# A change to a kernel

A Trainium2 kernel in raw Bass. Each change is traced through the code before it is run; then its result is given, and at the end why.

## The inputs

From the reference program:

~~~python
D_MODEL = 1024
BATCH = 1
SEQ = 128
DEPTH = 2
DEC_BATCH = 1
DEC_SEQ = 256
PAST_LEN = 128
GRID_W = 64
EPS = 1e-6
CONV_CH = 512
CONV_WIDTH = 31
N_Q_HEADS = 8
N_KV_HEADS = 2
Q_PER_KV = N_Q_HEADS // N_KV_HEADS
HEAD_DIM = 128
Q_BLOCK = 128
ROPE_THETA = 10000.0
ATTN_WIDTH = N_Q_HEADS * HEAD_DIM
KV_WIDTH = N_KV_HEADS * HEAD_DIM
IN0_WIDTH = 2 * CONV_CH + ATTN_WIDTH + 2 * KV_WIDTH
OUT0_WIDTH = CONV_CH + ATTN_WIDTH
SPLIT0 = [CONV_CH, 2 * CONV_CH, 2 * CONV_CH + ATTN_WIDTH, 2 * CONV_CH + ATTN_WIDTH + KV_WIDTH]
RET_HEADS = 8
RET_DK = 128
RET_DV = 256
RET_CHUNK = 128
RET_QK_WIDTH = RET_HEADS * RET_DK
RET_V_WIDTH = RET_HEADS * RET_DV
IN1_WIDTH = 2 * RET_QK_WIDTH + 3 * RET_V_WIDTH
SPLIT1 = [RET_QK_WIDTH, 2 * RET_QK_WIDTH, 2 * RET_QK_WIDTH + RET_V_WIDTH, 2 * RET_QK_WIDTH + 2 * RET_V_WIDTH]
N_GROUPS = 4
EXPERTS_PER_GROUP = 4
N_EXPERTS = N_GROUPS * EXPERTS_PER_GROUP
EXPERT_FF = 512
TOP_K = 2
~~~

The reference program's inputs, by name, type and shape:

~~~text
x_prompt: float32 [1, 128, 1024]
x_sample: float32 [1, 256, 1024]
cache_k0: float32 [1, 2, 128, 128]
cache_v0: float32 [1, 2, 128, 128]
state_ret_fwd1: float32 [1, 8, 128, 256]
state_ret_bwd1: float32 [1, 8, 128, 256]
c: float32 [1, 1024]
c_ctx: float32 [1024]
norm_mix_g0: float32 [1024]
mod_w0: float32 [1024, 6144]
mod_b0: float32 [6144]
in_w0: float32 [1024, 2560]
conv_w0: float32 [31, 512]
conv_b0: float32 [512]
conv_norm_g0: float32 [512]
conv_norm_b0: float32 [512]
q_norm_g0: float32 [128]
k_norm_g0: float32 [128]
out_w0: float32 [1536, 1024]
norm_ffn_g0: float32 [1024]
moe_grp_w0: float32 [1024, 4]
moe_grp_b0: float32 [4]
moe_rtr_w0: float32 [4, 1024, 4]
moe_rtr_b0: float32 [4, 4]
moe_w_gate0: float32 [16, 1024, 512]
moe_w_up0: float32 [16, 1024, 512]
moe_w_down0: float32 [16, 512, 1024]
norm_mix_g1: float32 [1024]
mod_w1: float32 [1024, 6144]
mod_b1: float32 [6144]
in_w1: float32 [1024, 8192]
ret_decay_fwd1: float32 [8]
ret_decay_bwd1: float32 [8]
out_w1: float32 [2048, 1024]
norm_ffn_g1: float32 [1024]
moe_grp_w1: float32 [1024, 4]
moe_grp_b1: float32 [4]
moe_rtr_w1: float32 [4, 1024, 4]
moe_rtr_b1: float32 [4, 4]
moe_w_gate1: float32 [16, 1024, 512]
moe_w_up1: float32 [16, 1024, 512]
moe_w_down1: float32 [16, 512, 1024]
final_norm_g: float32 [1024]
~~~

## The kernel

This version passes the check below. Parts that the changes do not touch are left out, as marked.

~~~python
from contextlib import ExitStack
import numpy as np
import concourse.bass as bass
from concourse import mybir
F32 = mybir.dt.float32
I32 = mybir.dt.int32
U32 = mybir.dt.uint32
ALU = mybir.AluOpType
ACT = mybir.ActivationFunctionType
AX = mybir.AxisListType.X
P = 128
D = 1024
KD = D // P
TT = 3
NT = TT * P
SLOT = 4096
NRING = 6
NSLOT = 8
LOW = 9100
CONV = 512
CB = CONV // P
TAPS = 31
PAD = TAPS // 2
MODW, MODS = 2048, 4
CTX0 = PAD
LAT0 = PAD + P + PAD + PAD
APAD = LAT0 + 2 * P + PAD
CVN = APAD - 2 * PAD
TOKCOL = [CTX0 - PAD, LAT0 - PAD, LAT0 - PAD + P]
QH, KH, HD = 8, 2, 128
HQK = QH + KH
QPK = QH // KH
RH, DK, DV = 8, 128, 256
NG, EG, NE = 4, 4, 16
PAIRS = NE // 2
FF = 512
CAP = 64
UNITS = NT // CAP
MORE = 10
DIRECT = PAIRS - 2
YROWS = (DIRECT + MORE) * P
EPS = 1e-6
BIG = 1e30
C_ID, C_ONE, C_IOTA, C_UPPER = 0, 128, 256, 320
C_DF, C_DB, C_MF, C_MB = 448, 576, 704, 832
C_COS, C_SIN = 960, 1216
C_SEL8, C_IOTA4, C_POS, C_EPS, C_SEL20 = 1472, 1480, 1484, 1488, 1490
C_TOK, C_E64, C_STEP, C_TRI = 1510, 1513, 1529, 1534
C_ALL = 1598
V_MODB, V_NG, V_CB, V_CNG, V_CNB, V_CW, V_COND = 0, 96, 128, 132, 136, 140, 264
V_RW, V_RB, V_DEC, V_QKG = 280, 600, 640, 656
V_ALL = 912
STEP_CHUNK = {"q": 0, "k": 2, "v": 4, "f": 8, "b": 12}
def plan_retention():
    def jobs(*steps):
        return [("job", s, t) for s in steps for t in range(TT)]
    def outs(j, a, b):
        return [("out", j, i) for i in range(a, b)]
    e = jobs("q0", "k0") + [("gate", 0, 0)] + jobs("v0") + [("turn", 0, 0)] + jobs("f0", "b0")
    f = jobs("v1", "f1", "b1")
    e += [("A", 0, 0)] + f[0:2] + [("B", 0, 0)] + f[2:4] + [("A", 1, 0)] + f[4:6] + [("C", 0, 0)] + f[6:7]
    e += [("B", 1, 0)] + f[7:9]
    f = jobs("v2", "f2", "b2")
    e += [("A", 2, 0)] + [("C", 1, 0)] + outs(0, 0, 6) + [("B", 2, 0)] + f[0:2] + [("A", 3, 0)] + f[2:4]
    e += [("C", 2, 0)] + f[4:5] + [("B", 3, 0)] + f[5:9] + [("C", 3, 0)]
    e += jobs("q1", "k1") + [("turn", 1, 0)]
    v, f = jobs("v3"), jobs("f3", "b3")
    e += [("A", 4, 0)] + outs(1, 0, 3) + [("B", 4, 0)] + outs(1, 3, 6) + [("A", 5, 0)] + v[0:1] + [("C", 4, 0)]
    e += v[1:2] + [("B", 5, 0)] + v[2:3] + [("A", 6, 0)] + f[0:1] + [("C", 5, 0)] + f[1:3] + [("B", 6, 0)]
    e += outs(2, 0, 3) + f[3:5] + [("A", 7, 0)] + f[5:6] + outs(2, 3, 6) + [("C", 6, 0)]
    e += [("B", 7, 0)] + [("half", 3, i) for i in range(3)] + [("C", 7, 0)] + outs(3, 0, 6)
    return e
RET = plan_retention()
STREAM, PLACE = [], []
MOE_SLOTS = ((2, 3, 6, 7, 4, 0, 5, 1), (4, 6, 2, 3, 0, 5, 7, 1))
LANDING = 6 * DIRECT - 2
TERMS, SUMS = 1, 2
HALF = 256
def moe_slots(order):
    n = len(order)
    return [order[(c if c < LANDING + n else c + 1) % n] for c in range(6 * PAIRS)]
def plan_stream():
    def put(kind, layer, chunks, slots):
        for i, c in enumerate(chunks):
            STREAM.append((kind, layer, c))
            PLACE.append(slots[i % len(slots)])
    first = [("mod", 0, c) for c in range(4)] + [("in", 0, 0), ("in", 0, 1)]
    for c in range(2, 5):
        first += [("in", 0, c)] + [("mod", 0, 3 * c - 2 + i) for i in range(TT) if 3 * c - 2 + i < 12]
    first += [("mod", 1, c) for c in range(12)] + [("out", 0, c) for c in (1, 2, 0)]
    for n, (kind, layer, c) in enumerate(first):
        put(kind, layer, [c], [n % 5])
    put("moe", 0, range(6 * PAIRS), moe_slots(MOE_SLOTS[0]))
    seen = []
    for kind, step, _ in RET:
        key = ("in", 1, step) if kind == "job" else ("out", 1, step) if kind == "out" else None
        if key and key not in seen:
            seen.append(key)
    for n, (kind, layer, c) in enumerate(seen):
        put(kind, layer, [c], [TERMS if n == len(seen) - 1 else (3, 0)[n % 2]])
    put("moe", 1, range(6 * PAIRS), moe_slots(MOE_SLOTS[1]))
plan_stream()
INDEX = {key: i for i, key in enumerate(STREAM)}
USES = [sum(PLACE[j] == PLACE[i] for j in range(i)) for i in range(len(STREAM))]
BEFORE = [max([j for j in range(i) if PLACE[j] == PLACE[i]], default=None) for i in range(len(STREAM))]
JOBS = {}
for _c, _k in ((0, CB), (1, CB), (2, TT), (3, TT), (4, TT)):
    for _t in range(_k):
        JOBS[(0, _c, _t)] = len(JOBS) + 1
for _kind, _s, _t in RET:
    if _kind == "job":
        JOBS[(1, _s, _t)] = len(JOBS) + 1
JOBS0 = 2 * CB + 3 * TT
MOD_BANK, MOD_COLS = (6, 1), (5, 0)
FIRST_BANKS = ((4, 0, 1), (7, 2, 3))
GLU_BANK = ((6, 1, 2, 3), (0, 4, 5, 7))
SECOND_BANKS = ((5, 6), (3, 4), (7, 5))
BACK = ((0, 0), (1, 0), (0, 1), (2, 0), (1, 1), (2, 1))
BACK_BANK = ((2, 3, 4, 7, 5, 6), (2, 3, 4, 7, 0, 1))
STEPS = ((4, 4, 1), (5, 4, 4))
def turn_bank(s, t, half):
    if s == 0:
        return FIRST_BANKS[half][t]
    return SECOND_BANKS[t][half] if s == 2 else 4 + 2 * (t % 2) + half
def unit_counts(l, p):
    n, d = (UNITS - 1) * (PAIRS * l + p), (UNITS - 1) * (2 * l + max(p - DIRECT, 0))
    return [n * STEPS[0][i] + d * (STEPS[1][i] - STEPS[0][i]) for i in range(3)] + [n - d, UNITS * (PAIRS * l + p)]
PLAIN = ("q0",)
STEPS1 = [st for kind, st, t in RET if kind == "job" and t == 0 and st not in PLAIN]
PAIR_NO = {st: n for n, st in enumerate(STEPS1)}
def bank_uses(ev):
    kind, st, t = ev
    if kind == "job" and st in PAIR_NO and t:
        return [("prod", st, 0), ("prod", st, 1)] if t == 1 else [("prod", st, 2)]
    return [ev] if kind in ("job", "out") else []
JOB_EVENTS = [e for e in RET if e[0] == "job"]
OUT_EVENTS = [e for e in RET if e[0] == "out"]
SHARED = [use for e in RET for use in bank_uses(e)]
ROPES = [e for e in JOB_EVENTS if e[1][0] in "qk" and e[2] > 0]
UNTIL = {e: n for n, e in enumerate(SHARED)}
COPIED = [e for e in JOB_EVENTS if e[2] == 0 or e[1] in PLAIN or (e[1][0] in "fb" and e[2] == 2)]
COPY_NO = {e: n + 1 for n, e in enumerate(COPIED)}
OUT_NO = {e: n + 1 for n, e in enumerate(OUT_EVENTS)}
ROPE_NO = {e: n + 1 for n, e in enumerate(ROPES)}
ROPED = {e: sum(r in RET[:RET.index(e)] for r in ROPES) for e in OUT_EVENTS}
LAST_JOB = JOBS[(1,) + JOB_EVENTS[-1][1:]]
def backbone_kernel(nc, x_in, cst, par, fgain, cache_k, cache_v, st_in, mod_w, in_w, out_w, w_gate,
                    w_up, w_down, y_out, new_k, new_v, st_out):
    with ExitStack() as ctx:
        def sb(name, shape, dt=F32):
            return ctx.enter_context(nc.sbuf_tensor(name, shape, dt))[:]
        def sem(name):
            return ctx.enter_context(nc.semaphore(name))
        PS = ctx.enter_context(nc.psum_tensor("PS", [P, 8, 512], F32))
# ... lines 155 to 158 left out
        C = sb("C", [P, C_ALL])
        V = sb("V", [P, V_ALL])
# ... lines 161 to 168 left out
        AREA = LOW + 2 * SLOT
# ... lines 170 to 175 left out
        def slot(i):
            if i < NRING:
                return ring[:, i * SLOT:(i + 1) * SLOT]
            o = LOW + (i - NRING) * SLOT
            return area[:, o:o + SLOT]
        def cutter(*areas):
            left = [[a, 0, n] for a, n in areas]
            def take(*shape):
                n = int(np.prod(shape))
                a = next(a for a in left if a[1] + n <= a[2])
                v = a[0][:, a[1]:a[1] + n]
                a[1] += n
                if len(shape) == 1:
                    return v
                names = "abcd"[:len(shape)]
                return v.rearrange(f"p ({' '.join(names)}) -> p {' '.join(names)}", **dict(zip(names, shape)))
            return take
        hd = [nc.dram_tensor(f"hd{l}", [NT, D], F32).ap() for l in range(2)]
        yd = nc.dram_tensor("yd", [YROWS + (UNITS - 1) * P, D], F32).ap()
# ... lines 195 to 212 left out
        ygate = [ysb, y_ov]
        back = [slot(MOE_SLOTS[l][LANDING % NSLOT]).rearrange("p (a b) -> p a b", a=4) for l in range(2)]
        y1, y2 = ([[back[l][:, c, :], back[l][:, 2 + c, :], G[:, c, :]] for l in range(2)] for c in range(2))
        fg = slot(MOE_SLOTS[1][1])[:, 0:D]
        a0 = cutter((area, AREA))
        apad, cv, tmp2 = a0(CB, APAD), a0(CB, CVN), a0(2, HQK, HD)
# ... lines 219 to 232 left out
        sg1, v1 = [s45(2, TT, 512)], [s45(TT, 512)]
        k1T, q1T = s45(4, NT), s45(4, NT)
        s6, s7 = cutter((slot(6), SLOT)), cutter((slot(7), SLOT))
        term = slot(TERMS).rearrange("p (a k n) -> p a k n", a=4, k=4)
        hsum = slot(SUMS)[:, 0:4 * 512].rearrange("p (a k n) -> p a k n", a=4, k=4)
        products = slot(SUMS)[:, 4 * 512:5 * 512]
        masks, ktok, kd = s6(RH, 2, P), s6(TT, 512), s6(4, P)
        v1.append(s7(TT, 512))
        st0, st1, smask = s7(2, 2, DV), s7(2, DV), s7(2, TT, P)
        a1 = cutter((area, LOW))
        yr, dec = a1(TT, 2, DV), a1(5, 2 * RH)
        a1(1776 - TT * 2 * DV - 10 * RH)
        sg1.append(a1(2, TT, 512))
        mixT, mix, stout, rtmp = a1(4, NT), a1(TT, DV), a1(2, DV), a1(2, 512)
        qtok = yr.rearrange("p a b c -> p a (b c)")
        smask_v = smask.rearrange("p a b c -> p (a b c)").rearrange("p (a b) -> p a b", a=TT)
        diag_1 = sg1[1].rearrange("p a b c -> p (a b c)")[:, 0:2 * D].rearrange("p (c k j) -> p c k j", c=2, k=KD)
        diags = [diag_0, diag_f, diag_1, diag_f]
# ... lines 251 to 282 left out
        dec_ready, mask_exp, mask_ready, job_copied, rope_done, turn_mm, turn_copied = map(sem, (
            "dec_ready", "mask_exp", "mask_ready", "job_copied", "rope_done", "turn_mm", "turn_copied"))
        kd_ready, rA_mm, smask_ready, st1_ready, rB_mm, yr_ready, yr_sq, yr_rms, mix_ready = map(sem, (
            "kd_ready", "rA_mm", "smask_ready", "st1_ready", "rB_mm", "yr_ready", "yr_sq", "yr_rms", "mix_ready"))
        mixT_mm, mixT_copied, stout_ready, state_out = map(sem, ("mixT_mm", "mixT_copied", "stout_ready", "state_out"))
# ... lines 288 to 290 left out
        def target(step):
            part = int(step[1])
            dst = sg1[part % 2][:, "fb".index(step[0]), :, :] if step[0] in "fb" else {
                "q": qtok, "k": ktok, "v": v1[part % 2]}[step[0]]
            return dst.rearrange("p a b -> p (a b)")
        def need(eng, s, value):
            if not isinstance(value, int) or value > 0:
                eng.wait_ge(s, value)
        def cols(t):
            return slice(t * P, (t + 1) * P)
        def cnd(t):
            return 0 if t == 0 else 1
        def arrived(eng, i):
            eng.wait_ge(ring_loaded[PLACE[i]], 16 * (USES[i] + 1))
        def wslot(i):
            kind, _, c = STREAM[i]
            wide = kind == "out" or (kind == "moe" and c % 6 >= 4)
            return slot(PLACE[i]).rearrange("p (k n) -> p k n", n=MODW if kind == "mod" else D if wide else 512)
# ... lines 309 to 323 left out
        def _(sp):
            def fill(i, src):
                sp.dma_start(slot(PLACE[i]), src).then_inc(ring_loaded[PLACE[i]], 16)
            def free(i):
                if BEFORE[i] is not None:
                    released(sp, BEFORE[i])
            def expert(l, c):
                return (w_gate, w_up, w_down)[c % 6 // 2][l][c // 6 * 2 + c % 2]
            def kept(l, k):
# ... lines 333 to 344 left out
                elif l == 1 and k == 6:
                    sp.wait_ge(rA_mm, 3 * RH)
                    sp.wait_ge(smask_ready, RH)
                    sp.wait_ge(kd_ready, RH)
                elif l == 1 and k > 4:
                    sp.wait_ge(rB_mm, TT * RH)
                    sp.wait_ge(yr_sq, RH)
            sp.dma_start(V[:, :], par).then_inc(par_loaded, 16)
            sp.dma_start(C[:, :], cst).then_inc(par_loaded, 16)
# ... lines 354 to 380 left out
        def _(pe):
            def modulation(l, chunks):
                def columns(g):
                    pe.wait_ge(mod_copied, g + 1)
                    for i in range(4):
                        o = ((g % 3) * 4 + i) * 8
                        mm = pe.matmul(PS[:, MOD_COLS[l], o:o + 8], modrow[:, g % 2, i * P:(i + 1) * P],
                                       C[:, C_SEL8:C_SEL8 + 8], start=True, stop=True)
                    mm.then_inc(mod_col_mm, 1)
# ... lines 390 to 405 left out
            def norm_turn(s):
                if s == 1:
                    pe.wait_ge(x_ready, TT)
                for t in range(TT):
                    turn_tile(s, t)
                if s:
                    pe.wait_ge(hT_dve, TT * s + 4)
                    pe.wait_ge(hT_act, TT * s + 4)
            def turn_tile(s, t):
                pe.wait_ge(xn_ready, TT * s + t + 1)
                for half in range(2):
                    if t == 2 and s:
                        pe.wait_ge(hT_act if half and s != 2 else hT_dve, TT * s + 2)
                    for i in range(4):
                        k = 4 * half + i
                        mm = pe.transpose(PS[:, turn_bank(s, t, half), i * P:(i + 1) * P], xn[:, t, k * P:(k + 1) * P], ident)
                    mm.then_inc(xnT_mm, 1)
            def gate_rows(s, banks, chunks=range(2)):
                for c in chunks:
                    pe.wait_ge(diag_ready, 2 * s + c + 1)
                    for half in range(2):
                        pe.matmul(PS[:, banks[2 * c + half], :], ones,
                                  diags[s][:, c, 4 * half:4 * half + 4, :].rearrange("p a b -> p (a b)"),
                                  start=True, stop=True).then_inc(gate_mm, 1)
            def project(lhs, rhs, out, order=range(KD), first=False):
                for n, k in enumerate(order):
                    if first:
                        pe.wait_ge(hT_dve if k < 4 else hT_act, k % 4 + 1)
                    mm = pe.matmul(out, lhs(k), rhs(k), start=n == 0, stop=n == KD - 1)
                return mm
# ... lines 436 to 509 left out
            def conv_tokens(t):
                if t == 2:
                    pe.wait_ge(z_ready, 1)
                for b in range(CB):
                    mm = pe.transpose(PS[:, 6 + t % 2, b * P:(b + 1) * P], cv[:, b, TOKCOL[t]:TOKCOL[t] + P], ident)
                mm.then_inc(ln_mm, 1)
            def conv_back(t):
                pe.wait_ge(z_ready, (2, 3, 3)[t])
                if t == 2:
                    pe.wait_ge(aT_ready, 1)
                for b in range(CB):
                    mm = pe.transpose(PS[:, (7, 6, 7)[t], b * P:(b + 1) * P], z[:, t, b * P:(b + 1) * P], ident)
                mm.then_inc(zT_mm, 1)
# ... lines 523 to 546 left out
            def experts(l):
# ... lines 548 to 578 left out
                def here(c):
                    i = INDEX[("moe", l, c)]
                    arrived(pe, i)
                    return wslot(i)
                def token_rows(p):
                    pe.wait_ge(early_ready, 2 * l + p - DIRECT + 1)
                    for t in range(TT):
                        mm = pe.matmul(PS[:, 7, p:p + 1], sel_ov[:, t, :], C[:, C_TOK + t:C_TOK + t + 1],
                                       start=t == 0, stop=t == TT - 1)
                    mm.then_inc(idx_mm, 1)
                def turn_tokens(p):
                    pe.wait_ge(g_loaded[p - DIRECT], 16 * (l + 1))
                    for half in range(2):
                        for i in range(4):
                            k = 4 * half + i
                            mm = pe.transpose(PS[:, 2 + half, i * P:(i + 1) * P], G[:, p - DIRECT, k * P:(k + 1) * P], ident)
                        mm.then_inc(gath_mm, 1)
                def up(j, g, W):
                    for k in range(KD):
                        for e in range(2):
                            mm = pe.matmul(PS[64 * e:64 * e + 64, j, :], g[:, k, 64 * e:64 * e + 64],
                                           W[e][:, k, :], start=k == 0, stop=k == KD - 1)
                    return mm
                def hid_turn():
                    for i in range(4):
                        mm = pe.transpose(PS[:, 4, i * P:(i + 1) * P], hid[:, i * P:(i + 1) * P], ident)
                    return mm
                def down(half, W):
                    for k in range(4):
                        for e in range(2):
                            mm = pe.matmul(PS[64 * e:64 * e + 64, 5 + half, :], hidT[:, k, 64 * e:64 * e + 64],
                                           W[e][:, k, half * 512:half * 512 + 512], start=k == 0, stop=k == 3)
                    return mm
                def gather(half, pick):
                    for i in range(4):
                        k = 4 * half + i
                        for t in range(TT):
                            mm = pe.matmul(PS[:, 2 + half, i * P:(i + 1) * P], h[:, t, k * P:(k + 1) * P],
                                           pick[:, t, :], start=t == 0, stop=t == TT - 1)
                    return mm
                def turn_picks(pick):
                    for t in range(TT):
                        mm = pe.transpose(PS[:, 7, t * P:(t + 1) * P], pick[:, t, :], ident)
                    return mm
                def scatter(p, n):
                    t, half = BACK[n]
                    return pe.matmul(PS[:, BACK_BANK[p - DIRECT][n], :], selT[:, t, :],
                                     ygate[cnd(t)][:, half * 512:half * 512 + 512], start=True, stop=True)
# ... lines 627 to 650 left out
                def pair(p):
# ... lines 652 to 658 left out
                    W = [here(6 * p), here(6 * p + 1)]
# ... lines 660 to 725 left out
            def out1(j, part, ks):
                i, t, half = INDEX[("out", 1, j)], part // 2, part % 2
                for k in ks:
                    mm = pe.matmul(PS[:, UNTIL[("out", j, part)] % 3, :], mixT[:, k, cols(t)],
                                   wslot(i)[:, k, half * 512:half * 512 + 512], start=k == 0, stop=k == 3)
                return mm
            def bank_free(n):
                if n >= 3:
                    kind, st, t = SHARED[n - 3]
                    if kind == "job":
                        pe.wait_ge(job_copied, COPY_NO[SHARED[n - 3]])
                    elif kind == "out":
                        pe.wait_ge(out_add, OUT_NO[SHARED[n - 3]])
                    elif t == 0:
                        pe.wait_ge(prod_copied, 2 * PAIR_NO[st] + 2)
                    else:
                        pe.wait_ge(sums_done, 6 * PAIR_NO[st] + 3 * t)
            def product(n, j, lhs, rhs):
                for k in range(4):
                    mm = pe.matmul(PS[:, n % 3, j * HALF:(j + 1) * HALF], lhs(k), rhs(k), start=k == 0, stop=k == 3)
                return mm
            for ev in RET:
                kind, a, b = ev
                if ev in UNTIL:
                    n = UNTIL[ev]
                    bank_free(n)
                if kind == "job" and ev not in UNTIL:
                    w, m = wslot(INDEX[("in", 1, a)]), PAIR_NO[a]
                    first, second, third = (UNTIL[("prod", a, i)] for i in range(3))
# ... lines 755 to 765 left out
                    else:
# ... lines 767 to 771 left out
                        mm.then_inc(proj_mm, 1)
                elif kind == "job":
                    i = INDEX[("in", 1, a)]
                    arrived(pe, i)
# ... lines 776 to 783 left out
                elif kind == "out":
                    arrived(pe, INDEX[("out", 1, a)])
                    pe.wait_ge(mixT_copied, 2 * (2 * a + 2))
                    out1(a, b, range(2 if ("half", a, b) in RET else 0, 4)).then_inc(out_mm, 1)
                elif kind == "half":
                    bank_free(UNTIL[("out", a, b)])
                    arrived(pe, INDEX[("out", 1, a)])
                    pe.wait_ge(mixT_copied, 2 * (2 * a + 1))
                    out1(a, b, range(2))
                elif kind == "gate":
                    gate_rows(2, [3, 4, 5, 6])
                elif kind == "turn":
                    if a == 0:
                        pe.wait_ge(gate_copied, 12)
                    pe.wait_ge(job_copied, COPY_NO[("job", f"k{a}", 0)])
                    pe.wait_ge(rope_done, ROPE_NO[("job", f"k{a}", 2)])
                    for t in range(TT):
                        for j, src in enumerate((qtok, ktok)):
# ... lines 802 to 805 left out
                elif kind == "A":
                    v = v1[a // 2 % 2]
                    o = (a % 2) * DV
                    pe.wait_ge(turn_copied, 6 * (a // 4 + 1))
                    need(pe, yr_ready, TT * a)
                    for t in range(TT):
                        mm = pe.matmul(PS[:, 3, cols(t)], k1T[:, a % 4, cols(t)], q1T[:, a % 4, cols(t)],
                                       start=True, stop=True)
                    mm.then_inc(rA_mm, 1)
                    pe.wait_ge(kd_ready, a + 1)
                    pe.wait_ge(job_copied, COPY_NO[("job", f"v{a // 2}", 0)])
                    pe.wait_ge(sums_done, 6 * PAIR_NO[f"v{a // 2}"] + 6)
                    for i, t in enumerate((0, 0, 1, 2)):
                        mm = pe.matmul(PS[:, 4 + i // 2, (i % 2) * DV:(i % 2 + 1) * DV], kd[:, i, :], v[:, t, o:o + DV],
                                       start=True, stop=True)
                        if i % 2:
                            mm.then_inc(rA_mm, 1)
                elif kind == "B":
                    v = v1[a // 2 % 2]
                    o = (a % 2) * DV
                    pe.wait_ge(smask_ready, a + 1)
                    need(pe, mixT_copied, 2 * a)
                    pe.wait_ge(st1_ready, a + 1)
                    pe.wait_ge(stout_ready, a + 1)
                    for t in range(TT):
                        own, state = ((6, None), (7, 3), (4, 5))[t]
                        for d in range(2):
                            mm = pe.matmul(PS[:, own, d * DV:(d + 1) * DV], smask[:, d, t, :], v[:, t, o:o + DV],
                                           start=True, stop=True)
                        if t:
                            for d in range(2):
                                s0 = st0[:, a % 2, d, :] if t == 1 + d else st1[:, d, :]
                                mm = pe.matmul(PS[:, state, d * DV:(d + 1) * DV], q1T[:, a % 4, cols(t)], s0,
                                               start=True, stop=True)
                        mm.then_inc(rB_mm, 1)
                elif kind == "C":
                    pe.wait_ge(mix_ready, a + 1)
                    for t in range(TT):
                        for i in range(2):
                            mm = pe.transpose(PS[:, 6 + t // 2, (t % 2 * 2 + i) * P:(t % 2 * 2 + i + 1) * P],
                                              mix[:, t, i * P:(i + 1) * P], ident)
                        if t:
                            mm.then_inc(mixT_mm, 1)
            experts(1)
        @block.scalar
        def _(act):
            def mod_copies(l, chunks):
                for c in chunks:
                    if c % MODS == MODS - 1:
                        g = 3 * l + c // MODS
                        act.wait_ge(mod_mm, 12 * l + c + 1)
                        need(act, mod_col_mm, g - 1)
                        act.activation(modrow[:, g % 2, :], PS[:, MOD_BANK[l] + g % 3 % 2, :], ACT.Copy).then_inc(mod_copied, 1)
            def preload(func):
                act.activation(stat[:, 62:63], eps, func)
            def norm_stats(s, t):
                if s and t == 0:
                    preload(ACT.Sqrt)
                if s == 0:
                    act.wait_ge(x_loaded[t], 16)
                else:
                    act.wait_ge(x_ready, TT * (s - 1) + t + 1)
                act.activation(junk, x[:, t, :], ACT.Square, accum_out=stat[:, t:t + 1]).then_inc(sumsq, 1)
                act.wait_ge(sumsq, TT * s + t + 1)
                act.activation(stat[:, 4 + t:5 + t], stat[:, t:t + 1], ACT.Sqrt, bias=eps, scale=1.0 / D).then_inc(rms, 1)
            def norm_evac(s, t):
                l, shift = s // 2, 24 * (s % 2)
                act.wait_ge(xnT_mm, 2 * (TT * s + t) + 2)
                act.wait_ge(gain_ready, (1, 2, 3, 3)[s])
                for i in range(4):
                    k = 4 + i
                    a = act.activation(hT[:, k, cols(t)], PS[:, turn_bank(s, t, 1), i * P:(i + 1) * P], ACT.Identity,
                                       bias=modc[:, l, shift + k, cnd(t):cnd(t) + 1], scale=gain[:, s, k, cnd(t):cnd(t) + 1])
                a.then_inc(hT_act, 1)
            def norm(s):
                for t in range(2):
                    norm_stats(s, t)
                if s == 2:
                    norm_evac(s, 0)
                norm_stats(s, 2)
                for t in range(s == 2, TT):
                    norm_evac(s, t)
            def first_evac():
                b = FIRST_BANKS[1]
                act.wait_ge(xnT_mm, 2 * TT)
                act.wait_ge(gain_ready, 1)
                for i in range(4):
                    k, c = 4 + i, slice(i * P, (i + 1) * P)
                    act.activation(hT[:, k, 0:P], PS[:, b[0], c], ACT.Identity, bias=modc[:, 0, k, 0:1],
                                   scale=gain[:, 0, k, 0:1])
                    act.activation(hT[:, k, P:NT].rearrange("p (a b) -> p a b", a=2), PS[:, b[1]:b[2] + 1, c],
                                   ACT.Identity, bias=modc[:, 0, k, 1:2], scale=gain[:, 0, k, 1:2]).then_inc(hT_act, 1)
            def gate_copies(s, banks):
                for i in range(4):
                    act.wait_ge(gate_mm, 4 * s + i + 1)
                    act.activation(gate_row[:, i // 2, (i % 2) * 512:(i % 2) * 512 + 512],
                                   PS[:, banks[i % len(banks)], :], ACT.Copy).then_inc(gate_copied, 1)
# ... lines 903 to 919 left out
            def head_rms(n):
                heads = 4 if n < 2 * TT else KH
                act.wait_ge(qk_sq, n + 1)
                act.activation(stat[:, 16 + 4 * (n % 2):16 + 4 * (n % 2) + heads],
                               stat[:, 24 + 4 * (n % 2):24 + 4 * (n % 2) + heads], ACT.Sqrt, bias=eps,
                               scale=1.0 / HD).then_inc(qk_rms, 1)
# ... lines 926 to 1005 left out
                def copy2(dst, bank):
                    for half in range(2):
                        a = act.activation(dst[:, half * 512:half * 512 + 512], PS[:, bank + half, :], ACT.Copy)
                    return a
                def gathered(p):
                    for half in range(2):
                        act.wait_ge(gath_mm, 2 * (base + p) + half + 1)
                        act.activation(gT[:, 4 * half:4 * half + 4, :].rearrange("p a b -> p (a b)"), PS[:, 2 + half, :],
                                       ACT.Copy).then_inc(gath_copied, 1)
                def store(src, at, landed):
                    act.dma_start(yd[bass.ds(at, P), :], src).then_inc(landed, 16)
# ... lines 1017 to 1037 left out
                def scale_back(t):
                    act.wait_ge(y1_back[t], 16 * (l + 1))
                    act.activation(y1[l][t], y1[l][t], ACT.Identity, scale=there[:, 0, t:t + 1]).then_inc(y1_scaled, 1)
# ... lines 1041 to 1105 left out
            def load_state(a):
                for d in range(2):
                    act.dma_start(st0[:, a % 2, d, :], st_in[d][a]).then_inc(st_loaded[a % 2], 16)
# ... lines 1109 to 1121 left out
                act.wait_ge(proj_mm, JOBS[(1, a, 1)])
                act.activation(target(a)[:, 1024 + HALF:1536], PS[:, UNTIL[("prod", a, 0)] % 3, 0:HALF],
                               ACT.Copy).then_inc(prod_copied, 1)
            load_state(0)
            load_state(1)
            act.activation(dec[:, 4, :], V[:, V_DEC:V_DEC + 16], ACT.Exp).then_inc(dec_ready, 1)
            act.wait_ge(dec_ready, 2)
            lgam = dec[:, 4, :]
            for d in range(2):
                for h0, pc in ((0, (0, 1)[d]), (1, (2, 3)[d])):
                    act.activation(dec[:, h0, d * RH:(d + 1) * RH], lgam[:, d * RH:(d + 1) * RH], ACT.Exp,
                                   scale=C[:, C_POS + pc:C_POS + pc + 1])
            act.activation(dec[:, 2, :], lgam, ACT.Exp, scale=float(P)).then_inc(dec_ready, 1)
            for a in range(RH):
                for d in range(2):
                    o = (C_DF, C_DB)[d]
                    i = act.activation(masks[:, a, d, :], C[:, o:o + P], ACT.Exp, scale=lgam[:, d * RH + a:d * RH + a + 1])
                i.then_inc(mask_exp, 1)
            for ev in RET:
                kind, a, b = ev
                if kind == "job" and a in PAIR_NO and b == 1:
                    copy_products(a)
                elif kind == "job" and ev in COPY_NO and ev not in UNTIL:
                    g = sg1[int(a[1]) % 2][:, "fb".index(a[0]), 1:TT, :]
                    act.wait_ge(sums_done, 6 * PAIR_NO[a] + 6)
                    act.activation(g, g, ACT.Silu).then_inc(job_copied, 1)
                elif kind == "job" and ev in COPY_NO:
                    act.wait_ge(proj_mm, JOBS[(1, a, b)])
                    bank, part = UNTIL[ev] % 3, int(a[1])
                    if a == "f1" and b == 0:
                        act.wait_ge(gate_mm, 12)
                    if a[0] == "q":
                        need(act, mix_ready, 4 * part)
                        if part == 0:
                            act.wait_ge(gate_copied, 8)
                    dst = {"q": qtok, "k": ktok, "v": v1[part % 2]}.get(a[0])
                    if a[0] in "fb":
                        dst = sg1[part % 2][:, "fb".index(a[0]), :, :]
                        need(act, mix_ready, 2 * (part - 1))
                    if a[0] == "v":
# ... lines 1162 to 1166 left out
                elif kind == "gate":
                    gate_copies(2, [3, 4, 5, 6])
                elif kind == "turn":
                    for t in range(TT):
                        for j, dst in enumerate((q1T, k1T)):
                            act.wait_ge(turn_mm, 6 * a + 2 * t + j + 1)
                            act.activation(dst[:, :, cols(t)], PS[:, 3 + j, :].rearrange("p (a b) -> p a b", a=4),
                                           ACT.Copy, scale=DK ** -0.5 if j else 1.0).then_inc(turn_copied, 1)
                elif kind == "A":
                    act.wait_ge(rA_mm, 3 * a + 2)
                    need(act, state_out, 32 * a)
                    act.activation(stout.rearrange("p a b -> p (a b)"), PS[:, 4, :], ACT.Copy).then_inc(stout_ready, 1)
                    act.wait_ge(stout_ready, a + 1)
                    for d in range(2):
                        act.dma_start(st_out[d][a], stout[:, d, :]).then_inc(state_out, 16)
                elif kind == "B":
                    if a == RH - 1:
                        preload(ACT.Sqrt)
                    act.wait_ge(yr_ready, TT * a + TT)
                    for t in range(TT):
                        for d in range(2):
                            out = (mix, smask_v)[d][:, t, :]
                            i = act.activation(out, yr[:, t, d, :], ACT.Square,
                                               accum_out=stat[:, 16 + 2 * t + d:17 + 2 * t + d])
                    i.then_inc(yr_sq, 1)
                    act.wait_ge(yr_sq, a + 1)
                    act.activation(stat[:, 24:30], stat[:, 16:22], ACT.Sqrt, bias=eps, scale=1.0 / DV).then_inc(yr_rms, 1)
                elif kind == "C":
                    o = 2 * (a % 2)
                    if a % 2 == 0:
                        need(act, out_mm, 6 + 6 * (a // 2) if a else 0)
                    act.wait_ge(mixT_mm, 2 * a + 1)
                    for t in range(2):
                        i = act.activation(mixT[:, o:o + 2, cols(t)],
                                           PS[:, 6, t * 2 * P:(t + 1) * 2 * P].rearrange("p (a b) -> p a b", a=2), ACT.Copy)
                    i.then_inc(mixT_copied, 1)
                    act.wait_ge(mixT_mm, 2 * a + 2)
                    act.activation(mixT[:, o:o + 2, cols(2)], PS[:, 7, 0:2 * P].rearrange("p (a b) -> p a b", a=2),
                                   ACT.Copy).then_inc(mixT_copied, 1)
                    if a + 2 < RH:
                        act.wait_ge(st1_ready, a + 1)
                        load_state(a + 2)
            act.wait_ge(state_out, 32 * RH)
            act.wait_ge(kv_out, 64)
            experts(1)
# ... lines 1212 to 1214 left out
        def _(pool):
# ... lines 1216 to 1252 left out
            experts(0)
            for a in range(RH):
                pool.wait_ge(mask_exp, a + 1)
                i = pool.tensor_tensor(masks[:, a, :, :], masks[:, a, :, :],
                                       C[:, C_MF:C_MF + 2 * P].rearrange("p (a b) -> p a b", a=2), ALU.mult)
                i.then_inc(mask_ready, 1)
            pool.wait_ge(dec_ready, 3)
            for a in range(RH):
                step = f"k{a // 4}"
                pool.wait_ge(job_copied, COPY_NO[("job", step, 0)])
                pool.wait_ge(rope_done, ROPE_NO[("job", step, 2)])
                need(pool, rA_mm, 3 * a)
                for i, (t, d) in enumerate(((0, 0), (0, 1), (1, 0), (2, 1))):
                    o = (a % 4) * P
                    w = pool.tensor_scalar(kd[:, i, :], ktok[:, t, o:o + P], dec[:, 1, d * RH + a:d * RH + a + 1],
                                           DK ** -0.5, ALU.mult, ALU.mult)
                w.then_inc(kd_ready, 1)
            experts(1)
        @block.vector
        def _(dve):
            links = [0]
            def mark(ins):
                links[0] += 1
                ins.then_inc(dve_chain, 1)
                return links[0]
            def link(ins):
                dve.wait_ge(dve_chain, mark(ins))
# ... lines 1280 to 1295 left out
            def scaled(s, t):
                dve.wait_ge(rms, TT * s + t + 1)
                link(dve.reciprocal(stat[:, 8 + t:9 + t], stat[:, 4 + t:5 + t]))
                if s == 4 and t == 0:
                    dve.wait_ge(fg_loaded, 16)
                if s < 4:
                    dve.tensor_scalar(xn[:, t, :], x[:, t, :], stat[:, 8 + t:9 + t], None, ALU.mult).then_inc(xn_ready, 1)
                else:
                    dve.scalar_tensor_tensor(h[:, t, :], x[:, t, :], stat[:, 8 + t:9 + t], fg, ALU.mult,
                                             ALU.mult).then_inc(y_ready, 1)
            def norm(s, ahead=0):
                l, shift = s // 2, 24 * (s % 2)
                def evac(t):
                    dve.wait_ge(xnT_mm, 2 * (TT * s + t) + 1)
                    for k in range(4):
                        i = dve.tensor_scalar(hT[:, k, cols(t)], PS[:, turn_bank(s, t, 0), k * P:(k + 1) * P],
                                              gain[:, s, k, cnd(t):cnd(t) + 1], modc[:, l, shift + k, cnd(t):cnd(t) + 1],
                                              ALU.mult, ALU.add)
                    i.then_inc(hT_dve, 1)
                for t in range(ahead, 2):
                    scaled(s, t)
                evac(0)
# ... lines 1318 to 1320 left out
            def first_norm():
                b = FIRST_BANKS[0]
                for t in range(TT):
                    scaled(0, t)
                mod_columns(0, 0, 0, 2, [0])
                dve.wait_ge(xnT_mm, 2 * TT - 1)
                for k in range(4):
                    c = slice(k * P, (k + 1) * P)
                    dve.tensor_scalar(hT[:, k, 0:P], PS[:, b[0], c], gain[:, 0, k, 0:1], modc[:, 0, k, 0:1], ALU.mult, ALU.add)
                    dve.tensor_scalar(hT[:, k, P:NT].rearrange("p (a b) -> p a b", a=2), PS[:, b[1]:b[2] + 1, c],
                                      gain[:, 0, k, 1:2], modc[:, 0, k, 1:2], ALU.mult, ALU.add).then_inc(hT_dve, 1)
            def gate_diag(s, chunks=range(2)):
                l, piece = s // 2, 16 + 24 * (s % 2)
                for c in chunks:
                    dve.tensor_tensor(diags[s][:, c, :, :], ident.unsqueeze(1).to_broadcast([P, KD, P]),
                                      modc[:, l, piece:piece + KD, c].unsqueeze(2).to_broadcast([P, KD, P]),
                                      ALU.mult).then_inc(diag_ready, 1)
            def rope(a, b, src, heads, t):
                cos = C[:, C_COS + P * (t - 1):C_COS + P * t].unsqueeze(1).to_broadcast([P, heads, P])
                sin = C[:, C_SIN + P * (t - 1):C_SIN + P * t].rearrange("p (x y j) -> p x y j", x=2, y=2)
                dve.tensor_tensor(a, src, cos, ALU.mult)
                for x in range(2):
                    s4 = src[:, :, 64 * x:64 * x + 64].rearrange("p h (y j) -> p h y j", y=2)
                    b4 = b[:, :, 64 * x:64 * x + 64].rearrange("p h (y j) -> p h y j", y=2)
                    for y in range(2):
                        i = dve.tensor_tensor(b4[:, :, y, :], s4[:, :, 1 - y, :],
                                              sin[:, x, y, :].unsqueeze(1).to_broadcast([P, heads, 32]), ALU.mult)
                link(i)
                return dve.tensor_tensor(src, a, b, ALU.add)
# ... lines 1350 to 1447 left out
                def wide(i):
                    return rs[:, i, :].unsqueeze(2).to_broadcast(t4)
                def first_max(val, low, hot):
                    link(dve.tensor_scalar(cd, val, 0.0, 8.0, ALU.is_lt, ALU.mult))
                    link(dve.tensor_tensor(cd, cd, row4, ALU.add))
                    link(dve.tensor_reduce(rs[:, low, :], cd, AX, ALU.min))
                    link(dve.tensor_tensor(hot, row4, wide(low), ALU.is_equal))
# ... lines 1455 to 1486 left out
                def picks(p, dst):
                    keys = key[:, :, 2 * p:2 * p + 2].unsqueeze(3).to_broadcast([P, TT, 2, CAP])
                    places = iota_cap.unsqueeze(1).unsqueeze(1).to_broadcast([P, TT, 2, CAP])
                    return dve.tensor_tensor(dst.rearrange("p t (e c) -> p t e c", e=2), keys, places, ALU.is_equal)
                def weighted(p, pick):
                    o = 2 * (p - DIRECT)
                    pick = pick.rearrange("p t (e c) -> p t e c", e=2)
                    return dve.tensor_tensor(pick, pick, wl[:, :, o:o + 2].unsqueeze(3).to_broadcast([P, TT, 2, CAP]), ALU.mult)
                def more_picks(p, count):
                    dve.tensor_scalar(key[:, :, 2 * p:2 * p + 2], key[:, :, 2 * p:2 * p + 2], -float(CAP), None,
                                      ALU.add).then_inc(ov_key, 1)
                    dve.wait_ge(ov_key, count)
                    picks(p, sel_ov).then_inc(ov_picks, 1)
                def token_rows(p):
                    dve.wait_ge(idx_mm, 2 * l + p - DIRECT + 1)
                    dve.tensor_copy(idx[:, p:p + 1], PS[:, 7, p:p + 1]).then_inc(idx_ready, 1)
# ... lines 1503 to 1535 left out
                def back_to_x(t):
                    dve.wait_ge(y1_scaled, TT * l + t + 1)
                    dve.wait_ge(y2_back[t], 16 * (l + 1))
                    link(dve.scalar_tensor_tensor(y1[l][t], y2[l][t], there[:, 1, t:t + 1], y1[l][t], ALU.mult, ALU.add))
                    link(dve.tensor_tensor(y1[l][t], y1[l][t], gate_row[:, cnd(t), :], ALU.mult))
                    dve.tensor_tensor(x[:, t, :], x[:, t, :], y1[l][t], ALU.add).then_inc(combined, 1)
                    dve.wait_ge(combined, TT * l + t + 1)
                def gated():
                    for half in range(2):
                        for c in range(2):
                            yield half, c, dve.tensor_tensor(ygate[c][:, half * 512:half * 512 + 512], PS[:, 5 + half, :],
                                                             gate_row[:, c, half * 512:half * 512 + 512], ALU.mult)
                def add(p, n):
                    t, half = BACK[n]
                    c = slice(half * 512, half * 512 + 512)
                    return dve.tensor_tensor(x[:, t, c], x[:, t, c], PS[:, BACK_BANK[p - DIRECT][n], :], ALU.add)
# ... lines 1552 to 1663 left out
            dve.wait_ge(dec_ready, 3)
            def roped(ev):
                _, a, b = ev
                src = (qtok if a[0] == "q" else ktok)[:, b, :].rearrange("p (a b) -> p a b", a=4)
                need(dve, rope_done, ROPE_NO[ev] - 1)
                rope(rtmp[:, 0, :].rearrange("p (a b) -> p a b", a=4), rtmp[:, 1, :].rearrange("p (a b) -> p a b", a=4),
                     src, 4, b).then_inc(rope_done, 1)
# ... lines 1671 to 1687 left out
                if b == 1:
                    dve.wait_ge(prod_copied, 2 * m + 1)
                    dve.tensor_tensor(dst[:, 512:512 + HALF], products[:, 0:HALF], products[:, HALF:],
                                      ALU.add).then_inc(sums_done, 1)
                    return
                second, third = (PS[:, UNTIL[("prod", a, i)] % 3, :] for i in (1, 2))
                dve.wait_ge(prod_copied, 2 * m + 2)
                dve.tensor_tensor(last, last, products[:, 0:HALF], ALU.add).then_inc(sums_done, 1)
                dve.wait_ge(prod_mm, 2 * m + 2)
                dve.wait_ge(sums_done, 6 * m + 2)
                dve.tensor_tensor(middle.rearrange("p (a b) -> p a b", a=2), last.unsqueeze(1).to_broadcast([P, 2, HALF]),
                                  second.rearrange("p (a b) -> p a b", a=2), ALU.add).then_inc(sums_done, 1)
                dve.wait_ge(proj_mm, JOBS[(1, a, 2)])
                dve.wait_ge(sums_done, 6 * m + 3)
                dve.tensor_tensor(last, last, third[:, 0:HALF], ALU.add).then_inc(sums_done, 1)
                dve.tensor_tensor(middle, middle, third, ALU.add).then_inc(sums_done, 1)
                dve.wait_ge(sums_done, 6 * m + 4)
                dve.tensor_tensor(last, last, third[:, HALF:], ALU.add).then_inc(sums_done, 1)
            order = [e for e in RET if e != ("C", 6, 0)]
            order.insert(order.index(("out", 2, 3)), ("C", 6, 0))
            for ev in order:
                kind, a, b = ev
                if kind == "job" and a in PAIR_NO:
                    pair_sums(a, b)
                    if a[0] in "qk" and b == 2:
                        dve.wait_ge(sums_done, 6 * PAIR_NO[a] + 6)
                        roped(("job", a, 1))
                        roped(ev)
                elif kind == "job" and b and a[0] in "qk":
                    dve.wait_ge(job_copied, COPY_NO[ev])
                    roped(ev)
                elif kind == "out":
                    t, half = b // 2, b % 2
                    s = slice(half * 512, half * 512 + 512)
                    dve.wait_ge(out_mm, 6 + OUT_NO[ev])
                    if OUT_NO[ev] == 1:
                        dve.wait_ge(gate_copied, 12)
                    need(dve, rope_done, ROPED[ev])
                    dve.tensor_tensor(rtmp[:, 0, :], PS[:, UNTIL[ev] % 3, :], gate_row[:, cnd(t), s],
                                      ALU.mult).then_inc(out_add, 1)
                    dve.wait_ge(out_add, OUT_NO[ev])
                    i = dve.tensor_tensor(x[:, t, s], x[:, t, s], rtmp[:, 0, :], ALU.add)
                    if a == 3 and half:
                        i.then_inc(x_ready, 1)
                        dve.wait_ge(x_ready, 6 + t + 1)
                        if t == 1:
                            dve.wait_ge(state_out, 32 * RH)
                            scaled(3, 0)
                    else:
                        link(i)
                elif kind == "A":
# ... lines 1739 to 1747 left out
                    for d in range(2):
                        i = dve.scalar_tensor_tensor(st1[:, d, :], st0[:, a % 2, d, :], dec[:, 2, d * RH + a:d * RH + a + 1],
                                                     PS[:, 5, d * DV:(d + 1) * DV], ALU.mult, ALU.add)
                    i.then_inc(st1_ready, 1)
                elif kind == "B":
                    need(dve, mix_ready, a)
                    for t in range(TT):
                        own, state = ((6, None), (7, 3), (4, 5))[t]
                        dve.wait_ge(rB_mm, TT * a + t + 1)
                        if t == 0:
                            dve.tensor_copy(yr[:, 0].rearrange("p a b -> p (a b)"), PS[:, own, :]).then_inc(yr_ready, 1)
                            continue
                        for d in range(2):
                            c = slice(d * DV, (d + 1) * DV)
                            j = mark(dve.tensor_scalar(yr[:, t, d, :], PS[:, state, c],
                                                       dec[:, 0, d * RH + a:d * RH + a + 1], None, ALU.mult))
                        dve.wait_ge(dve_chain, j)
                        dve.tensor_tensor(yr[:, t].rearrange("p a b -> p (a b)"), yr[:, t].rearrange("p a b -> p (a b)"),
                                          PS[:, own, :], ALU.add).then_inc(yr_ready, 1)
                elif kind == "C":
                    dve.wait_ge(yr_rms, a + 1)
                    link(dve.reciprocal(stat[:, 30:36], stat[:, 24:30]))
                    need(dve, mixT_mm, 2 * a)
                    dve.wait_ge(job_copied, COPY_NO[("job", f"b{a // 2}", 2)])
                    for t in range(TT):
                        for d in range(2):
                            i = dve.scalar_tensor_tensor(yr[:, t, d, :], yr[:, t, d, :], stat[:, 30 + 2 * t + d:31 + 2 * t + d],
                                                         sg1[a // 2 % 2][:, d, t, (a % 2) * DV:(a % 2 + 1) * DV],
                                                         ALU.mult, ALU.mult)
                    link(i)
                    dve.tensor_tensor(mix, yr[:, :, 0, :], yr[:, :, 1, :], ALU.add).then_inc(mix_ready, 1)
            experts(1)
            for t in range(TT):
# ... lines 1781 to 1819 left out
def kernel(**inputs):
# ... lines 1821 to 1825 left out
    def chunks(v):
        return v.reshape(-1, P).T
# ... lines 1828 to 1840 left out
    def given(name, v):
        arrays[name] = _np.ascontiguousarray(v)
        return nc.dram_tensor(name, v.shape, _mybir.dt.from_np(v.dtype), kind="ExternalInput").ap()
    def made(name, shape):
        return nc.dram_tensor(name, shape, _mybir.dt.from_np(_np.dtype("float32")), kind="ExternalOutput").ap()
# ... lines 1846 to 1850 left out
    def slots(w, rows, columns):
        r, n = w.shape[0] // rows, w.shape[1] // columns
        w = w.reshape(r, rows // P, P, n, columns).transpose(3, 0, 2, 1, 4)
        return w.reshape(n * r, P, rows // P * columns)
# ... lines 1855 to 1858 left out
    args += [made("y_out", (NT, D)), made("new_k", (KH, P, HD)), made("new_v", (KH, P, HD)),
             [made("new_st_f", (RH, DK, DV)), made("new_st_b", (RH, DK, DV))]]
    backbone_kernel(nc, *args)
    r = _run(nc, [arrays], core_ids=[0]).results[0]
# ... lines 1863 to 1865 left out
~~~

## The check

Each version is built for the chip and then run in the instruction-level simulator with its race detector on. The run must end, and the outputs must be finite and agree with the reference within bounds. A version can fail by a data race, a semaphore race, a deadlock, NaN or inf, wrong values, a read of memory that it has not written, or a refusal by the build. The simulator fills memory that was never written with NaN and refuses most reads of bytes that still belong to an earlier tile.

## Change 1, to the kernel above

~~~diff
--- before.py
+++ after.py
@@ -63,16 +63,16 @@
     f = jobs("v2", "f2", "b2")
     e += [("A", 2, 0)] + [("C", 1, 0)] + outs(0, 0, 6) + [("B", 2, 0)] + f[0:2] + [("A", 3, 0)] + f[2:4]
     e += [("C", 2, 0)] + f[4:5] + [("B", 3, 0)] + f[5:9] + [("C", 3, 0)]
-    e += jobs("q1", "k1") + [("turn", 1, 0)]
+    e += jobs("q1", "k1") + outs(1, 0, 3) + [("turn", 1, 0)]
     v, f = jobs("v3"), jobs("f3", "b3")
-    e += [("A", 4, 0)] + outs(1, 0, 3) + [("B", 4, 0)] + outs(1, 3, 6) + [("A", 5, 0)] + v[0:1] + [("C", 4, 0)]
-    e += v[1:2] + [("B", 5, 0)] + v[2:3] + [("A", 6, 0)] + f[0:1] + [("C", 5, 0)] + f[1:3] + [("B", 6, 0)]
-    e += outs(2, 0, 3) + f[3:5] + [("A", 7, 0)] + f[5:6] + outs(2, 3, 6) + [("C", 6, 0)]
-    e += [("B", 7, 0)] + [("half", 3, i) for i in range(3)] + [("C", 7, 0)] + outs(3, 0, 6)
+    e += [("A", 4, 0)] + outs(1, 3, 6) + [("B", 4, 0)] + v[0:1] + [("A", 5, 0)] + v[1:2] + [("C", 4, 0)] + v[2:3]
+    e += [("B", 5, 0)] + f[0:1] + [("A", 6, 0)] + f[1:2] + [("C", 5, 0)] + f[2:3] + [("B", 6, 0)]
+    e += f[3:5] + [("A", 7, 0)] + f[5:6] + outs(2, 0, 3) + [("C", 6, 0), ("B", 7, 0)] + outs(2, 3, 6)
+    e += [("half", 3, i) for i in range(3)] + [("C", 7, 0)] + outs(3, 0, 6)
     return e
 RET = plan_retention()
 STREAM, PLACE = [], []
-MOE_SLOTS = ((2, 3, 6, 7, 4, 0, 5, 1), (4, 6, 2, 3, 0, 5, 7, 1))
+MOE_SLOTS = ((2, 3, 6, 7, 4, 0, 5, 1), (4, 6, 2, 0, 5, 7, 3, 1))
 LANDING = 6 * DIRECT - 2
 TERMS, SUMS = 1, 2
 HALF = 256
@@ -1703,8 +1703,12 @@
                 dve.tensor_tensor(middle, middle, third, ALU.add).then_inc(sums_done, 1)
                 dve.wait_ge(sums_done, 6 * m + 4)
                 dve.tensor_tensor(last, last, third[:, HALF:], ALU.add).then_inc(sums_done, 1)
-            order = [e for e in RET if e != ("C", 6, 0)]
-            order.insert(order.index(("out", 2, 3)), ("C", 6, 0))
+            ahead = {0: ("job", "f1", 1), 1: ("job", "b1", 2), 2: ("job", "v2", 1), 3: ("job", "b2", 1), 4: ("A", 5, 0),
+                     5: ("A", 6, 0), 6: ("out", 2, 0)}
+            order = list(RET)
+            for a, ev in ahead.items():
+                order.remove(("C", a, 0))
+                order.insert(order.index(ev), ("C", a, 0))
             for ev in order:
                 kind, a, b = ev
                 if kind == "job" and a in PAIR_NO:
~~~

### Trace

1. The hunks in order.
   - `plan_retention`: `outs(1,0,3)` moves ahead of `("turn",1,0)`, and `outs(1,3,6)` moves between A4 and B4. The v3, f3 and b3 jobs are spread one at a time. `outs(2,0,3)` now stands before C6, and `outs(2,3,6)` stands after B7. This touches the rotation of banks 0–2, `SHARED`, `UNTIL`, `ROPED`, `STREAM`, and the waits on `mixT`, `out_mm` and `mixT_copied`.
   - `MOE_SLOTS[1]`: the slot order becomes 4,6,2,0,5,7,3,1 instead of 4,6,2,3,0,5,7,1.
   - Vector `order`: C0 to C6 are each moved before a named event. This touches `yr`, `mix`, `stat`, `yr_rms`, `mixT_mm` and `mix_ready`.

2. The new tail of `RET`, written out: q1, k1, out(1,0..2), turn1, A4, out(1,3..5), B4, v3_0, A5, v3_1, C4, v3_2, B5, f3_0, A6, f3_1, C5, f3_2, B6, b3_0, b3_1, A7, b3_2, out(2,0..2), C6, B7, out(2,3..5), half3 ×3, C7, out(3,0..5). Here `f = jobs("f3","b3")`, so `f[3:5]` is b3_0 and b3_1, and `f[5:6]` is b3_2.

3. Outs of job 1 before turn 1. Is `mixT` complete by then? PE waits `pe.wait_ge(mixT_copied, 2 * (2 * a + 2))` = 8, which C0–C3 give at two each. PE and ScalarE both reach C3 before q1. The scratch `rtmp` is shared with the ropes. `need(dve, rope_done, ROPED[ev])` now counts every q1 and k1 rope, and the Vector engine issues those earlier in its own order. This closes.

4. Does turn 1 still find banks 3 and 4 drained? PE waits `rope_done` for k1 tile 2. On the Vector queue that rope follows B3's reads of banks 3, 4 and 5, and those reads are tied to `yr_ready`. PE A4 also waits `yr_ready` 12. Lines 802–805 are left out, but nothing printed points at a conflict here.

5. Bank rotation. `SHARED` and `UNTIL` are rebuilt from the new `RET`. The Vector `order` moves only C events, so job and out events keep `RET` order there. `bank_free(n)` waits on event n−3 by its own count (`OUT_NO`, `PAIR_NO`, `COPY_NO`), all recomputed. For half3 i = 0..2 the predecessors are out(2,3..5), which PE issued just before. No bank is taken twice by the rotation.

6. Vector `order`, first trips. C0 lands after A1 and before f1_1. It waits `yr_rms` 1 (ScalarE B0), `mixT_mm` 0 and `job_copied` of b0_2, all upstream. C1 lands between b1_1 and b1_2. It waits `mixT_mm` 2, which is PE C0 ahead of B1. C2 lands before v2_1 and waits `mixT_mm` 4, from PE C1 ahead of B2. C3 lands before b2_1 and waits 6, from PE C2 ahead of B3.

7. Vector `order`, later trips. C4 precedes A5 and waits `mixT_mm` 8. C5 precedes A6 and waits 10, from PE C4, which stands before B5. C6 precedes out(2,0) and waits 12 plus `job_copied` of b3_2. The Vector b3_2 sums come first, and ScalarE's copy follows them without needing C6. All seven anchors lie after their own B and, with the waits above met, no cycle arises from this hunk in the new `RET`.

8. Does `mix` get overwritten early? C a waits `mixT_mm` 2a before writing `mix`. ScalarE B a+1 uses `mix` as Square output only after `yr_ready`. That hangs on PE B a+1, which itself waits `mixT_copied` 2(a+1), past the transposes of C a. The write is ordered.

9. Weight slots. `LANDING` = 34 and 34 % 8 = 2, so `order[2]` is slot 2 before and after; `back` does not move. `MOE_SLOTS[1][1]` is still 6, so `fg` does not move. In `STREAM`, b3 (n = 17) now takes slot 0 and out2 (n = 18) takes slot 3, so slot 3 is free later than slot 0, which matches slot 3 being refilled late. `USES` and `BEFORE` are recomputed. `released` and most of `kept` are left out, so nothing more is claimed.

10. Does moving `outs(2,3,6)` past B7 respect the single `mixT`? `mixT` is `a1(4, NT)`. ScalarE C writes `mixT[:, o:o + 2, ...]` with `o = 2 * (a % 2)`, so C6 overwrites planes 0–1, which job 2's outs read. The guard is
    `if a % 2 == 0: need(act, out_mm, 6 + 6 * (a // 2) if a else 0)`.
    For a = 2 the value is 12 and for a = 4 it is 18. For a = 6 it is 24.

11. What has `out_mm` reached on PE? Six come from layer 0, consistent with the Vector wait `6 + OUT_NO[ev]`. Job 0 adds 6, job 1 adds 6, and out(2,0..2) adds 3, giving 21 when PE reaches C6. The missing three are out(2,3..5), which PE meets only after B7. At a = 4 the same test closes: out(1,3..5) precede B4, so 18 is reached.

12. Can PE pass B7 first? PE C6 needs only `mix_ready` 7, which step 7 supplies, and it raises `mixT_mm` to 14. PE B7 then runs `need(pe, mixT_copied, 2 * a)` = 14. The copies so far, C0–C5, give 12. The last two come from ScalarE C6, both behind its `out_mm` 24 wait. So PE B7 waits for ScalarE C6, ScalarE C6 waits for out(2,3..5), and those sit behind B7 in PE's stream.

13. Could anything else break the cycle? ScalarE walks `RET` unmodified, so C6 comes before B7 there with its wait first. The only printed increments of `out_mm` in this phase are `out1(...).then_inc(out_mm, 1)`, and half adds none. PE executes waits in program order, and the Trainium skill describes MATMULs as starting and completing in program order, with only LDWEIGHTS pulled ahead. The Vector engine, after C6 and out(2,0..2), stops at B7 on `rB_mm` 22 and cannot help. In the earlier `RET`, all six outs of job 2 preceded C6, so 24 was reached there.

14. Weighing. Steps 3 to 9 leave no printed fault ahead of this point. The cycle in steps 10 to 13 does not depend on timing: PE holds `out_mm` at 21 while ScalarE needs 24, and `mixT_copied` stays at 12 while PE needs 14. The forecast is a hang at B7 of the retention layer.

Verdict before the run: it deadlocks (chance of passing: 3 in 100).

### Result

The version deadlocked.

~~~text
DeadlockException: Deadlock detected!
simulate(): machine quiescent with 12 timeline(s) still parked — deadlock:
  Core 0: PE waits for ACT, ACT waits for PE.
  The program has branches, so an instruction said to be still to come may never run.
  Core 0: PE is stuck at I-4230 (EventSemaphore, just before kernel.py:833): mixT_copied (Sem234) is 12 and must be >= 14. ACT I-7907 (Activation, kernel.py:1200) would add 1, but comes 2 instructions after I-7905, where ACT is stuck; 3 more instructions would add to it.
  Core 0: ACT is stuck at I-7905 (EventSemaphore, just before kernel.py:1200): out_mm (Sem131) is 21 and must be >= 24. PE I-4247 (Matmult, kernel.py:729) would add 1, but comes 15 instructions after I-4230, where PE is stuck; 8 more instructions would add to it.
  Core 0: DVE is stuck at I-11490 (TensorCopy, kernel.py:1762): rB_mm (Sem228) is 21 and must be >= 22. PE I-4232
~~~

## Trying a fix

Steps 10 to 13 already found this cycle: PE parks before line 833 with `mixT_copied` 12 of 14, ACT before line 1200 with `out_mm` 21 of 24. The message is cut inside DVE's `rB_mm` entry, 21 of 22. The repair must issue out(2,3..5) ahead of B7, yet may leave them behind C6's transposes.

~~~diff
--- before.py
+++ after.py
@@ -68,5 +68,5 @@
     e += [("A", 4, 0)] + outs(1, 3, 6) + [("B", 4, 0)] + v[0:1] + [("A", 5, 0)] + v[1:2] + [("C", 4, 0)] + v[2:3]
     e += [("B", 5, 0)] + f[0:1] + [("A", 6, 0)] + f[1:2] + [("C", 5, 0)] + f[2:3] + [("B", 6, 0)]
-    e += f[3:5] + [("A", 7, 0)] + f[5:6] + outs(2, 0, 3) + [("C", 6, 0), ("B", 7, 0)] + outs(2, 3, 6)
+    e += f[3:5] + [("A", 7, 0)] + f[5:6] + outs(2, 0, 3) + [("C", 6, 0)] + outs(2, 3, 6) + [("B", 7, 0)]
     e += [("half", 3, i) for i in range(3)] + [("C", 7, 0)] + outs(3, 0, 6)
     return e
~~~

PE transposes C6, then issues out(2,3..5), so `out_mm` reaches 24 without ACT's C6 copies. Those copies raise `mixT_copied` to 14 and free B7. The Vector engine does C6 and all six outs before B7, so their banks drain too. `SHARED` keeps its order, since neither B nor C enters it. The remaining risk is a fault in the new slot order or the early Vector trips, whose left-out waits cannot be checked. Chance of passing: 85 in 100.

The patched version passed the check.

The run confirms that this cycle is gone and that no other fault stops the check; the patched version was not run on a chip. The patch cures the fault without an added wait and keeps the other moves, none of them tested alone. It gives up out(2,3..5) standing behind B7. "must issue out(2,3..5) ahead of B7" is too strong: B7 could instead go before C6, with its `mixT_copied` wait and its use of `mix` changed, and with a wait before PE's C6 transposes until the Vector engine has read B7's results from banks 6 and 7.

## Why change 1 failed

The guard `need(act, out_mm, 6 + 6 * (a // 2) if a else 0)` asks, at every even C, that all outs of the earlier jobs have read `mixT`. B7's `need(pe, mixT_copied, 2 * a)` asks that C6's transposes have left banks 6 and 7. Together they put job 2's outs before B7. Before the change all six preceded C6. The rule comes from the code. A chip would hang too (not run): the Trainium skill, "Debugging Trainium Hangs", names unsatisfiable semaphore waits as a cause.

The trace in hindsight. The forecast was right, and by the real cause. Steps 10 to 13 decided it, and their counts hold. One slip does not touch the verdict: step 1 says that the b3 jobs are spread one at a time, but b3_0 and b3_1 stand together, as step 2 lists them. The result settles the question raised in step 13, whether anything else could break the cycle. Steps 4 and 9 rest partly on left-out lines (turn 1, `released`, `kept`). The first run stops before it tests the slot order for the second expert layer in full; the patched version leaves that hunk untouched and passes.

To carry over. When events are reordered in a list that several engines walk, recount the waits of the moved events and also those of unmoved events that count a moved event's increments, here C6's wait on `out_mm`. An increment that stands later in the list is a fault only if its engine cannot reach it until the waiting engine has moved on, so follow the producing engine's own waits up to that increment. Waits written as closed formulas such as `2 * a` or `6 + 6 * (a // 2)` do not adapt to a new order.
